# A change to a kernel

A Trainium2 kernel in raw Bass. Each change is traced through the code before it is run; then its result is given, and at the end why.

## The inputs

From the reference program:

~~~python
D_MODEL = 2048
BATCH = 1
SEQ = 256
DEPTH = 1
MIX_WIDTH = D_MODEL
MLA_WIDTH = D_MODEL // 2
HGRN_WIDTH = MIX_WIDTH - MLA_WIDTH
MLA_HEADS = 8
MLA_V_DIM = MLA_WIDTH // MLA_HEADS
MLA_NOPE_DIM = 128
MLA_ROPE_DIM = 64
MLA_Q_RANK = D_MODEL // 4
MLA_KV_RANK = D_MODEL // 8
ROPE_BASE = 10000.0
Q_BLOCK = 128
HGRN_HEADS = 8
HGRN_KEY_DIM = 128
HGRN_VAL_DIM = HGRN_WIDTH // HGRN_HEADS
HGRN_QK_WIDTH = HGRN_HEADS * HGRN_KEY_DIM
HGRN_CHUNK = 64
D_FF = 4 * D_MODEL
NORM_EPS = 1e-6
N_MOD = 6
IN_WIDTH = MLA_Q_RANK + MLA_KV_RANK + MLA_ROPE_DIM + 3 * HGRN_QK_WIDTH + 2 * HGRN_WIDTH
GRID_W = 64
WIN_R = 8
WIN_C = 16
ATTN_HEADS = 8
HEAD_DIM = 128
D_ATTN = ATTN_HEADS * HEAD_DIM
D_CONV = D_MODEL // 2
CONV_WIDTH = 31
CONV_PAD = CONV_WIDTH // 2
D_FF_2 = -(-8 * D_MODEL // (3 * 256)) * 256
EPS = 1e-6
IN_SPLITS = [D_ATTN, D_ATTN, D_ATTN, D_CONV, D_CONV, D_MODEL, D_MODEL]
N_IN = sum(IN_SPLITS)
_drawn_inputs = setup_inputs
def setup_inputs(seed=0):
    out = dict(first_inputs(seed))
    for name, value in second_inputs(seed + 1).items():
        if name != "x":
            out[name + "_2"] = value
    return out
def setup_inputs(seed=0):
    import zlib
    import numpy as np
    out = dict(_drawn_inputs(seed))
    spreads = {}
    factors = {'post_mix_g': 2.77,
     'pre_mlp_g': 2.831,
     'post_mlp_g': 2.819,
     'q_norm_g': 8.0,
     'kv_norm_g': 5.683,
     'hgrn_norm_g': 12.739,
     'hgrn_lb_logits_fwd': 3.093,
     'hgrn_lb_logits_bwd': 3.414,
     'rpb_2': 2.677,
     'conv_ln_b_2': 3.74,
     'b_dw_2': 2.782}
    for name, (base, spread) in spreads.items():
        noise = np.random.default_rng([zlib.crc32(name.encode()), seed]).standard_normal(out[name].shape)
        drawn = base * np.exp(spread * noise) if base else spread * noise
        out[name] = __import__('jax').numpy.asarray(drawn.astype(out[name].dtype))
    for name, factor in factors.items():
        out[name] = (out[name] * factor).astype(out[name].dtype)
    return out
~~~

## The kernel

This version passes the check below. Parts that the changes do not touch are left out, as marked.

~~~python
from contextlib import ExitStack
import numpy as np
import concourse.bass as bass
from concourse import mybir
F32 = mybir.dt.float32
F32R = mybir.dt.float32r
I32 = mybir.dt.int32
U8 = mybir.dt.uint8
ALU = mybir.AluOpType
ACT = mybir.ActivationFunctionType
AX = mybir.AxisListType
P = 128
T = 256
D = 2048
DT = D // P
HEADS = 8
KT = 4
CW = 256
NK = 2
NW = 512
SLOTS = 4
MW = 1024
PAIRS = 1, 2, 2, 2, 1
BLOCKS = len(PAIRS)
FIRST_PAIR = [sum(PAIRS[:b]) for b in range(BLOCKS)]
WIDTH = [2 * P * n for n in PAIRS]
PIECE_ROWS = [4 // n for n in PAIRS]
PIECES = [DT // r for r in PIECE_ROWS]
PIECE_OF = [(b, p) for b in range(BLOCKS) for p in range(PIECES[b])]
FIRST_PIECE = [sum(PIECES[:b]) for b in range(BLOCKS)]
SHIFT_OPS = [sum(PIECE_ROWS[b] for b, _ in PIECE_OF[:n]) for n in range(len(PIECE_OF) + 1)]
OPENING_GROUPS = 2 * DT // 8
MOD_SLOTS = 4
# ... lines 34 to 36 left out
EPS = 1e-6
Q_RANK, KV_RANK, ROPE = 512, 256, 64
D_FF, D_FF2 = 8192, 5632
N_MOD = 6
MLA_SCALE = 192 ** -0.5
NA_SCALE = 128 ** -0.5
GRID_W, WIN_C, WIN_R, GRID_ROWS = 64, 16, 8, 4
RPB_H, RPB_W = 2 * WIN_R - 1, 2 * WIN_C - 1
TAPS = 31
PAD = TAPS // 2
LEVELS = [1, 2, 4, 8, 16, 32, 64]
NARROW = 5
# ... lines 49 to 52 left out
VECTORS = [("c", 16), ("b_mod", 96), ("pre_mix_g", 16), ("post_mix_g", 16), ("pre_mlp_g", 16),
# ... lines 54 to 56 left out
           ("conv_ln_g_2", 8), ("conv_ln_b_2", 8), ("w_dw_2", 8 * TAPS)]
COLUMN, _at = {}, 0
for _name, _rows in VECTORS:
# ... lines 60 to 66 stand in the diff
C_STRIPS = C_HEAD + STRIP + 1
C_COLS = C_STRIPS + 1
def constants():
    c = np.zeros((P, C_COLS), np.float32)
    c[:, C_IDENT:C_IDENT + P] = np.eye(P)
    half = ROPE // 2
    for first in (0, ROPE):
# ... lines 74 to 86 left out
    masks = np.zeros((P, 2, NARROW, STRIP // 2), np.int32)
# ... lines 88 to 94 left out
         "tokens_part": 0, "tokens_add": 0, "tokens_raw": 0}
LATENT_ORDER = 2, 6, 0, 4, 1, 5, 3
# ... lines 97 to 103 stand in the diff
FIRST_LO = {1: (6, 7), 2: (6, 7), 3: (6, 7), 4: (3, 3)}
ROPE_AT = (0, 0), (0, 3), (1, 3)
FIRST_CHUNK = 12
class Packed:
    def __init__(self, source, panels, width=CW, col0=0, row_tiles=DT, depth=KT):
        self.source, self.panels, self.width, self.col0 = source, panels, width, col0
        self.row_tiles, self.depth = row_tiles, min(depth, row_tiles)
        self.n_chunks = row_tiles // self.depth
    def lay_out(self, w):
        cut = w[0, :, self.col0:self.col0 + self.panels * self.width]
        tiles = cut.reshape(self.n_chunks, self.depth, P, self.panels, self.width)
# ... lines 115 to 141 left out
    pieces = []
    for block, p in PIECE_OF:
# ... lines 144 to 150 left out
    def __init__(self, packed, w, act, row_tile=0, row_tiles=DT, panel0=0, tiles=(0, P), out=None,
                 kind="plain", tmp=None):
        self.packed, self.w, self.act, self.row_tile, self.row_tiles = packed, w, act, row_tile, row_tiles
        self.panel0, self.width, self.tiles, self.out, self.kind = panel0, packed.width, tiles, out, kind
        self.tmp = tmp
        self.by_token = kind.startswith("tokens")
        assert packed.depth == min(NK if self.by_token else KT, row_tiles) and row_tile % packed.depth == 0
        self.chunks = [(k, packed.depth) for k in range(0, row_tiles, packed.depth)]
# ... lines 159 to 161 left out
    def __init__(self, name, iters, body, side=(), outer=False):
        self.name, self.iters, self.body, self.side = name, iters, body, list(side)
        self.chunks = [(b, k0, kn) for b, (lin, _, _) in enumerate(body) for k0, kn in lin.chunks]
        if outer:
            self.chunks.sort(key=lambda c: c[1])
        self.n_chunks = len(self.chunks)
        self.n_panels = len(body)
        self.slot_uses = [sum(j % SLOTS == s for j in range(self.n_chunks)) for s in range(SLOTS)]
# ... lines 170 to 172 left out
    pieces = 0
    for ph in phases:
        ph.piece0 = pieces
# ... lines 176 to 178 left out
    chunks, uses, panels, extras, halves = 0, list(uses), 0, 0, 0
    last = [None] * SLOTS
    for ph in phases:
        ph.chunk0, ph.use0, ph.panel0, ph.extra0, ph.half0 = chunks, list(uses), panels, extras, halves
        ph.last_before = list(last)
        for s in range(SLOTS):
            uses[s] += ph.slot_uses[s] * ph.iters
        ph.n_extra = sum(EXTRA[lin.kind] for lin, _, _ in ph.body)
# ... lines 187 to 197 left out
def build(nc, d, out):
    ctx = ExitStack()
    with ctx:
        at = [-(-nc.sbuf_base // 32) * 32]
        SBUF_END = nc.sbuf_usable_end
        def place(name, shape, dt, offset=None):
            size = int(np.prod(shape[1:])) * {F32: 4, F32R: 4, I32: 4, U8: 1}[dt]
            size = -(-size // 32) * 32
            if offset is None:
                offset = at[0]
                at[0] += size
            assert offset + size <= SBUF_END, (name, offset, size)
            return nc.alloc_sbuf_tensor_at(name, shape, dt, offset=offset)
        def sem(name):
            return ctx.enter_context(nc.semaphore(name))
# ... lines 213 to 217 left out
        x_at = at[0]
        x_tok = place("x_tok", [P, 2, D], F32)
        acts_at = at[0]
        acts = place("acts", [P, DT, 2, T], F32R)
        big = at[0]
        at[0] += BIG_BYTES
        half_sum = place("half_sum", [P, 2, 2, T], F32)
        cols = place("cols", [P, N_COLUMNS], F32)
        consts = place("consts", [P, C_COLS], F32)
        masks = place("masks", [P, 2, NARROW, STRIP // 2], U8)
        ones = place("ones", [P, P], F32)
        silu_c = place("silu_c", [P, 2 * DT], F32)
        mods = place("mods", [P, N_MOD * DT], F32)
        gains = place("gains", [P, DT], F32)
        lb = place("lb", [P, 4, HEADS], F32)
        ring = place("ring", [P, 4, T], F32)
# ... lines 234 to 239 stand in the diff
        y_sums = place("y_sums", [P, 2, D // NW], F32)
        x_sums = place("x_sums", [P, 2, D // NW], F32)
        y_root = place("y_root", [P, 2], F32)
        mean_x = place("mean_x", [P, 2], F32)
        parts = place("parts", [P, 2, 2, D // NW], F32)
        whole = place("whole", [P, 2, 2], F32)
        x_root = place("x_root", [P, 2], F32)
        y_before = place("y_before", [P, 2], F32)
# ... lines 248 to 256 stand in the diff
        mod_w = place("mod_w", [P, MOD_SLOTS, MW], F32, big + 72 * size_tile)
        scale_rows = mod_acc[:, 1, 0:NW]
# ... lines 259 to 264 stand in the diff
        hf = place("hf", [P, HEADS, T], F32, x_at + 8 * size_tile)
        a_off = place("a_off", [P, 2, HEADS, P], F32, x_at + 8 * size_tile)
# ... lines 267 to 303 left out
        bias = place("bias", [P, 2, HEADS, GRID_ROWS, GRID_W], F32, big + 72 * size_tile)
# ... lines 305 to 384 left out
        scale_used, shift_used, gains_ready = sem("scale_used"), sem("shift_used"), sem("gains_ready")
# ... lines 386 to 416 left out
        def opening_slot(n, section):
            slot = 2 * (n % 2) + 1 - section
            return (mod_more, slot, more_landed[slot]) if n % 4 >= 2 else (mod_w, slot, mod_landed[slot])
# ... lines 420 to 440 left out
            def __init__(self, sem_, base=0):
                self.sem, self.base = sem_, base
# ... lines 443 to 447 left out
        def count(name, steps):
            if name not in shared:
                shared[name] = [sem(name), 0]
            c = Count(*shared[name])
            shared[name][1] += steps
            return c
        class Split:
            def __init__(self, src, tiles, dst):
                self.src, self.tiles, self.dst = src, tiles, dst
                self.hi = count("split_hi", tiles // 2)
                self.lo = count("split_lo", tiles // 2)
        class Attention:
            def __init__(self, v_tok, prob, prob_t, dst, scale, bias=None, lag=1, paired=False):
                self.dst, self.paired = dst, paired
                self.steps = UNITS + lag + 2 if paired else ATT_STEPS
                self.lag, self.depth = lag, prob.shape[1]
                self.v_tok, self.prob, self.prob_t = v_tok, prob, prob_t
                self.scale, self.bias = scale, bias
                self.scores = count("att_scores", UNITS)
                self.biased = count("att_biased", UNITS if bias is not None else 0)
                self.maxed = count("att_maxed", 2 * UNITS)
                self.exped = count("att_exped", UNITS)
                self.inverted = count("att_inverted", UNITS)
                self.normed = count("att_normed", UNITS)
                self.turned = count("att_turned", UNITS)
                self.moved = count("att_moved", UNITS)
                self.out = count("att_out", HEADS)
                self.hi = count("att_hi", HEADS)
                self.lo = count("att_lo", HEADS)
# ... lines 477 to 497 left out
        class Tokens:
            def __init__(self, y, row, gain=None, partial=False, row_landed=None, stream=True, expand=False):
                self.y, self.row, self.gain, self.partial, self.stream = y, row, gain, partial, stream
                self.expand = expand
                self.row_mm = count("row_mm", 1 if row_landed is None else 0)
                self.row_moved = count("row_moved", 4 if row_landed is None else 0)
                self.row_ready = self.row_moved(4) if row_landed is None else (row_landed, 16)
                self.first_half = count("first_half", 1)
                self.half_added = count("y_half_added", 1 if partial else 0)
                self.squared = count("y_squared", 8)
                self.weighed = count("y_weighed", 5 if partial else 4)
                self.stat = count("y_stat", 5)
                self.added = count("x_added", 8)
# ... lines 511 to 527 stand in the diff
        o_2 = Tokens(y_2, row_2, partial=True, row_landed=row_2_landed)
        t_3 = Turn(x_tok, column("mix_pre_g_2", 0, DT), halves=1, of=o_2)
        att2 = Attention(v2_tok, prob2, prob2_t, heads_2, NA_SCALE, bias, lag=2)
# ... lines 531 to 549 left out
            return o.added((ADDED if o.expand else ADDED_LATE).index((half, quarter)) + 1)
# ... lines 551 to 561 stand in the diff
        diag_mm, diag_moved = map(sem, ("diag_mm", "diag_moved"))
        ho_stat, ln_stat = Count(sem("ho_stat")), Count(sem("ln_stat"))
        level_mm, level_selected, level_updated, level_placed, off_mm, off_moved = map(
# ... lines 565 to 578 left out
        gate_ready, out_stored = map(sem, ("gate_ready", "out_stored"))
        bias_rows, raw_rows = (t[:].rearrange("p s h i c -> p (s h i c)").rearrange("p (g n c) -> p g n c", n=8, c=GRID_W)
                               for t in (bias, bias_raw))
        block = ctx.enter_context(nc.Block())
        @block.sync
        def _(sp):
            def load_x():
                for half in range(2):
                    sp.dma_start(x_tok[:, half, :], d["x"][0, half * P:(half + 1) * P, :]).then_inc(x_loads, 16)
# ... lines 588 to 597 left out
            def chunk(ph, it, j, first):
# ... lines 599 to 601 left out
                if free is not None:
                    sp.wait_ge(lo_ready, free)
                slot = j % SLOTS
                to = wide[0][:, slot, 0:kn, 0:lin_.width] if lin_.by_token else w_raw[:, slot, 0:kn, 0:lin_.width]
                sp.dma_start(to, lin_.rows(p0 + it * stride, k0).rearrange("p (k n) -> p k n", k=kn)
                             ).then_inc(landed[slot], 16)
# ... lines 608 to 611 left out
            def side(ph, it, n, section, r, i):
                slot = (ph.piece0 + n) % MOD_SLOTS
                if ph.piece0 + n >= MOD_SLOTS:
                    sp.wait_ge(side_products, piece_seq(ph, it, n) - (MOD_SLOTS - 1))
                else:
                    last_use = len(PIECE_OF) - 4 + slot // 2
                    if slot % 2 == 0:
                        sp.wait_ge(scale_used, last_use + 1)
                    else:
                        sp.wait_ge(shift_used, SHIFT_OPS[last_use + 1])
# ... lines 622 to 632 stand in the diff
                    for piece in early_pieces(ph, j):
                        side(ph, 0, *piece)
                    if ph.name == "w_oa" and j == 12:
                        sp.wait_ge(ho_mm, HEADS)
# ... lines 637 to 643 left out
            for g in range(8):
                half, quarter = divmod(g, 4)
                cut = slice(quarter * NW, (quarter + 1) * NW)
                sp.wait_ge(*o_4.added(g + 1))
                sp.dma_start(out[0, half * P:(half + 1) * P, cut], y_4[:, half, cut]).then_inc(out_stored, 16)
# ... lines 649 to 658 stand in the diff
                lin_, p0, _ = ph.body[b]
# ... lines 660 to 669 left out
            for k in range(DT):
                if k >= 4:
                    pool.wait_ge(*t_2.lo(k - 3))
                pool.wait_ge(*t_2.hi(k + 1))
                pool.tensor_scalar(ring[:, k % 4, :], acts[:, k, 0, :].bitcast(F32), tile[:, c0 + k:c0 + k + 1], None,
                                   ALU.subtract).then_inc(t_2.ring.sem, 1)
# ... lines 676 to 679 left out
            pool.dma_start(row_2[:, :], gate_row[0:1, :].to_broadcast([P, D])).then_inc(row_2_landed, 16)
# ... lines 681 to 696 left out
        def _(pe):
# ... lines 698 to 833 left out
            def beside(ph, j, first):
# ... lines 835 to 875 left out
                if ph.name == "up_0" and first and j < 2:
                    turn(turns[ph.name], range(4 * j + 8, 4 * j + 12))
# ... lines 878 to 888 stand in the diff
                    mm = pe.matmul(ps[i * STRIP:(i + 1) * STRIP, 4, :], ones[:, 0:STRIP],
# ... lines 890 to 896 left out
            def keep_warm(bank, n):
                for _ in range(n):
# ... lines 899 to 918 stand in the diff
                if block:
# ... lines 920 to 925 left out
                for i in range(tiles):
                    mm = pe.matmul(ps[:, 7, i:i + 1], scale_rows[:, i * P:(i + 1) * P],
                                   consts[:, C_STRIPS:C_STRIPS + 1], start=False, stop=True, skip_group_check=True)
                if block == BLOCKS - 1:
# ... lines 930 to 969 stand in the diff
                        kept = BLOCK_CHUNKS[block - 2] - len(INSIDE[block - 1]) if block >= 2 else 0
# ... lines 971 to 982 left out
            def turn_latent():
# ... lines 984 to 986 left out
                for k in range(7):
                    for half in range(2):
                        src = q_tok[:, half, k * P:(k + 1) * P] if k < 4 else \
# ... lines 990 to 1148 left out
        def _(act):
# ... lines 1150 to 1246 left out
            def latent_scale():
                act.wait_ge(lat_stat, 4)
                for b, (tok, rank) in enumerate(((q_tok, Q_RANK), (kv_tok, KV_RANK))):
                    for half in range(2):
                        act.activation(tok[:, half, 0:rank], tok[:, half, 0:rank], ACT.Identity,
                                       scale=lat_root[:, b, half:half + 1]).then_inc(lat_scaled, 1)
            def latent_high():
                act.wait_ge(lat_turned, 1)
                for k in LATENT_ORDER:
                    src = ps[:, k % 4, k // 4 * T:(k // 4 + 1) * T]
                    if k == 6:
                        act.copy(kr, src).then_inc(kr_moved, 1)
                    else:
                        act.activation(lat[:, k, 0, :], src, ACT.Identity, scale=latent_gain(k)).then_inc(lat_hi, 1)
            def keep_rows(n):
                act.wait_ge(rows_summed, n)
                act.wait_ge(mod_mm, OPENING_GROUPS + 2 * (n - 1))
                act.copy(mod_rows[:, :], ps[:, 4, :]).then_inc(rows_kept, 1)
            def keep_row(o):
                for i in range(4):
                    act.wait_ge(*o.row_mm(1))
                    act.copy(o.row[:, i * NW:(i + 1) * NW], ps[:, 4 + i, :]).then_inc(o.row_moved.sem, 1)
            def pieces():
# ... lines 1270 to 1282 stand in the diff
                if o.expand:
                    act.wait_ge(*o.power(7 if half else 6))
                if o.partial:
# ... lines 1286 to 1289 left out
                    src = o.y[:, half, b * NW:(b + 1) * NW]
                else:
# ... lines 1292 to 1295 left out
                    src = ps[:, 2 * bank_pair(ph, b) + half, :]
                act.activation(square, src, ACT.Square,
                               accum_out=y_sums[:, half, b:b + 1]).then_inc(o.squared.sem, 1)
            def scale_half(o, t, half, quarter):
                act.wait_ge(*t.stat(3 * half + 3))
                act.wait_ge(*added_at(o, half, quarter))
                cut = slice(quarter * NW, (quarter + 1) * NW)
                act.activation(t.xh[:, half, cut], x_tok[:, half, cut], ACT.Identity,
                               scale=x_root[:, half:half + 1]).then_inc(t.scaled.sem, 1)
# ... lines 1305 to 1330 left out
            def root(ap, stat, half=0):
                act.wait_ge(*stat(3 * half + 1))
                act.activation(ap, ap, ACT.Sqrt).then_inc(stat.sem, 1)
# ... lines 1334 to 1357 left out
            def beside(ph, it, j, first):
# ... lines 1359 to 1396 left out
                if ph.name == "att_o":
                    if 2 <= j <= 5:
                        for k in (2 * j - 4, 2 * j - 3):
                            act.wait_ge(ln_center, k + 1)
                            act.activation(cb[:, k, :], zc[:, k, :], ACT.Square).then_inc(ln_sq, 1)
# ... lines 1402 to 1407 left out
                    if j in (12, 13):
                        for k in range(4 * j - 48, 4 * j - 44):
                            act.wait_ge(ln_norm, k + 1)
                            act.activation(cb[:, k, :], zc[:, k, :], ACT.Sigmoid,
                                           bias=column("conv_ln_b_2", k)).then_inc(ln_sig, 1)
# ... lines 1413 to 1417 left out
                if ph.name == "conv_o" and j in (5, 7, 9, 11):
                    act.wait_ge(extra, ph.extra0 + j - 3)
# ... lines 1420 to 1465 stand in the diff
                    act.wait_ge(opening_mm, block)
                act.copy(scale_rows[:, 0:WIDTH[block]], ps[:, 6, 0:WIDTH[block]]).then_inc(row_out, 1)
            def after_opening():
                token_squares(phases[0], 2)
            def forget_step(j):
# ... lines 1471 to 1479 left out
                if j in (34, 35, 38, 39):
# ... lines 1481 to 1484 left out
                    for h in range(4 * quad, 4 * quad + 4):
                        act.activation(f[:, h, :], f[:, h, :], ACT.Identity, scale=lb[:, 2 * i + 1, h:h + 1],
                                       bias=lb[:, 2 * i, h:h + 1]).then_inc(f_done, 1)
# ... lines 1488 to 1534 left out
            def load_root():
                act.activation(spare[:, 1:2], spare[:, 0:1], ACT.Sqrt)
# ... lines 1537 to 1597 left out
        def _(dve):
# ... lines 1599 to 1682 left out
                w = cols[:, bass.ds(tile + (COLUMN["w_dw_2"] + tap * HEADS), 1)]
# ... lines 1684 to 1749 left out
            def token_evict(ph, b):
# ... lines 1751 to 1765 left out
                else:
# ... lines 1767 to 1770 left out
                    dve.wait_ge(*o.squared(2 * b + 1))
# ... lines 1772 to 1777 left out
            def weigh(o, b):
# ... lines 1779 to 1784 left out
                else:
                    to = o.y[:, :, cut]
                    dve.wait_ge(*o.squared(2 * b + 2))
                dve.tensor_tensor(to, o.y[:, :, cut],
                                  o.row[:, cut].rearrange("p (o n) -> p o n", o=1).to_broadcast([P, 2, NW]),
                                  ALU.mult).then_inc(o.weighed.sem, 1)
# ... lines 1791 to 1797 stand in the diff
                dve.scalar_tensor_tensor(o.row[:, min(b, 2) * NW:(min(b, 2) + 1) * NW], weighed(o, half, b), 2.0 / D, x_tok[:, half, b * NW:(b + 1) * NW], ALU.mult,
                                         ALU.mult, accum_out=parts[:, half, 0, b:b + 1]).then_inc(o.crossed.sem, 1)
            def stream_root(o, t, half):
# ... lines 1801 to 1808 left out
                dve.tensor_scalar(x_root[:, half:half + 1], mean_x[:, half:half + 1], 0.0, EPS, ALU.max,
                                  ALU.add).then_inc(t.stat.sem, 1)
            def inverse_root(sums, ap, stat, squared):
                dve.wait_ge(*squared(8))
                link(dve.tensor_reduce(mean_x[:, :], sums[:, :, :], AX.X, ALU.add))
                link(dve.tensor_scalar(mean_x[:, :], mean_x[:, :], 1.0 / D, None, ALU.mult))
                dve.tensor_scalar(ap, mean_x[:, :], EPS, None, ALU.add).then_inc(stat.sem, 1)
                invert_root(ap, stat)
            def output_sums(o):
                dve.wait_ge(*o.squared(6))
# ... lines 1819 to 2041 left out
            def take_mods(before, bank):
                dve.wait_ge(mod_mm, before + 2)
                at_ = 8 * before
                turned = ps[:, bank, :].rearrange("p (i j s) -> p j i s", j=STRIPS, s=STRIP)[:, :, :, 0]
                to, less = (c.rearrange("p (j i) -> p j i", j=STRIPS)
                            for c in (mods[:, at_:at_ + DT], column("b_mod", at_, DT)))
                dve.tensor_tensor(to, turned, less, ALU.add).then_inc(mods_done, 2)
                dve.wait_ge(mods_done, before + 2)
# ... lines 2050 to 2059 stand in the diff
                        take_block(block - 1)
                    if block == 1:
# ... lines 2062 to 2064 left out
                    for p in range(n):
                        if (block, p) == (1, APPLIED_BEHIND):
                            apply_block(0)
# ... lines 2068 to 2077 stand in the diff
                                if at_piece == p:
                                    remainder(phases[0], 0, 3 * FIRST_PAIR[block - 1] + c)
                        if 0 < block < BLOCKS:
                            for c, at_piece in enumerate(FIRST_LO[block]):
                                if at_piece == p:
                                    remainder(phases[0], 0, 3 * FIRST_PAIR[block] + c)
# ... lines 2084 to 2091 stand in the diff
                tile, slot, arrived = opening_slot(n, 0)
                dve.wait_ge(arrived, 16 * (n // 4 + 1))
# ... lines 2094 to 2105 left out
            def take_block(block):
                t0, tiles = 2 * FIRST_PAIR[block], 2 * PAIRS[block]
# ... lines 2108 to 2122 left out
                dve.scalar_tensor_tensor(gains[:, k], mods[:, DT + t0:DT + t0 + tiles], 1.0,
                                         column("pre_mix_g", t0, tiles), ALU.add, ALU.mult).then_inc(gains_ready, 1)
                dve.wait_ge(gains_ready, block + 1)
# ... lines 2126 to 2143 stand in the diff
                        dve.tensor_tensor(lb[:, 2 * i, :], column(name, 0, HEADS), column(name, HEADS, HEADS),
                                          ALU.subtract).then_inc(lb_diff, 1)
# ... lines 2146 to 2214 left out
            def level_update(step):
# ... lines 2216 to 2218 left out
                late, early = 1 - way, way
# ... lines 2220 to 2232 left out
            def rope_angles(part):
                c1 = 6.28125
                c2 = float(np.float32(np.floor((TWO_PI - c1) * 2 ** 21) / 2 ** 21))
                c3 = TWO_PI - c1 - c2
# ... lines 2237 to 2242 stand in the diff
                    return
# ... lines 2244 to 2253 left out
            def rope(i):
# ... lines 2255 to 2260 left out
                turned = ps[:, 4 + i, 0:n * T].rearrange("p (h t) -> p h t", t=T)
                sin, cos = (cos_sin[:, k:k + 1, :].to_broadcast([P, n, T]) for k in (1, 0))
                dve.tensor_tensor(rot[:, 0:n, :], turned, sin, ALU.mult).then_inc(rot_done, 1)
# ... lines 2264 to 2297 left out
def follow_stream(eng, phases, split, evict, hooks, beside, opening=None, boundary=None, boundaries=()):
# ... lines 2299 to 2326 left out
    before = None
    for ph, after in zip(phases, [*phases[1:], None]):
# ... lines 2329 to 2332 left out
                run(ph, it, False, (ph, it - 1, last, False), after)
# ... lines 2334 to 2354 stand in the diff
def kernel(**inputs):
    import concourse.bacc as bacc
# ... lines 2357 to 2365 stand in the diff
    apart = {"w_uq": w_uq, "w_ukv": heads.transpose(0, 1, 3, 2, 4).reshape(1, KV_RANK, -1)}
    for name, packed in packed_weights().items():
        arrays[f"in_{name}"] = packed.lay_out(apart.get(packed.source, inputs[packed.source]))
# ... lines 2369 to 2376 left out
~~~

## The check

Each version is built for the chip and then run in the instruction-level simulator with its race detector on. The run must end, and the outputs must be finite and agree with the reference within bounds. A version can fail by a data race, a semaphore race, a deadlock, NaN or inf, wrong values, a read of memory that it has not written, or a refusal by the build. The simulator fills memory that was never written with NaN and refuses most reads of bytes that still belong to an earlier tile. The race detector takes semaphore waits and drains, with what follows from them, as order. Queue order serves between TensorE's matmuls and transposes, except in the row-tile case below; on another engine it does not order a compute instruction's write after an earlier compute instruction's read, whatever the distance. It also counts as data races, when nothing orders them, two engines on one PSUM bank and 32-partition quadrant, reads included; two matmuls from different row tiles of one tiling mode into one bank and quadrant; and two Pool instructions in which different Q7 cores both read or both write the same 16 partitions, the cores being counted from each operand's start partition. A wait on an engine's compute instruction covers its earlier compute instructions. Most reads of SBUF or PSUM bytes last written under another tensor's name are refused, padding included.

## Change 1, to the kernel above

~~~diff
--- before.py
+++ after.py
@@ -60,7 +60,6 @@
     COLUMN[_name] = _at
     _at += _rows
 N_COLUMNS = _at
-V_TILES = -(-N_COLUMNS // P)
 C_IDENT, C_RT, C_WIN, C_FREQ, C_HEAD = 0, 128, 256, 320, 321
 STRIP = 32
 STRIPS = P // STRIP
@@ -97,7 +96,7 @@
 LATENT_ROUNDED = {2: 1, 0: 3, 4: 3, 1: 5, 5: 5, 3: 6}
 BLOCK_CHUNKS = [3 * n for n in PAIRS]
 KEPT = 2
-EARLY_TURNS = 2
+WARM_BEHIND = 2
 APPLIED_BEHIND = 2
 INSIDE = {1: (2, 4, 7), 2: (1, 2, 4, 6, 7), 3: (1, 2, 4, 6, 7), 4: (1, 2, 3, 3)}
 LATER_LO = {1: (3, 5), 2: (0, 1, 3, 5), 3: (0, 1, 3, 5), 4: (0, 1, 3, 3), 5: (0,)}
@@ -234,6 +233,7 @@
         rstd = place("rstd", [P, T], F32)
         small = place("small", [P, 16, 4], F32)
         spare = place("spare", [P, 2], F32)
+        eps = place("eps", [P, 1], F32)
         square = ring[:, 0:2, :].rearrange("p k t -> p (k t)")
         gate_col = place("gate_col", [P, DT], F32)
         lat_root = place("lat_root", [P, 2, 2], F32)
@@ -248,9 +248,7 @@
         size_tile = T * 4
         ps = ctx.enter_context(nc.psum_tensor("ps", [P, 8, 512], F32))
         ident = consts[:, C_IDENT:C_IDENT + P]
-        v_rows = place("v_rows", [P, V_TILES, P], F32, big + 2 * D * 4)
-        masks_i = place("masks_i", [P, NARROW * STRIP], I32, big + (2 * D + V_TILES * P) * 4)
-        x_diag = place("x_diag", [P, 2, P], F32, big + 24 * size_tile)
+        masks_i = place("masks_i", [P, NARROW * STRIP], I32, big + 2 * D * 4)
         x_turned = place("x_turned", [P, DT, T], F32, big + 48 * size_tile)
         mod_acc_2 = place("mod_acc_2", [P, 2, MW], F32, big + 48 * size_tile)
         mod_acc = place("mod_acc", [P, 2, MW], F32, big + 64 * size_tile)
@@ -259,6 +257,7 @@
         mod_more = place("mod_more", [P, MOD_SLOTS, MW], F32, big)
         tmp_up = place("tmp_up", [P, 2, 2, T], F32, big + 88 * size_tile)
         lat = place("lat", [P, 6, 2, T], F32R, x_at)
+        x_squares = place("x_squares", [P, DT, T], F32, x_at)
         a_diag = place("a_diag", [P, HEADS, 2, P], F32, x_at)
         a_units = a_diag[:].rearrange("p h s t -> p (h s) t")
         a_near = square.rearrange("p (u t) -> p u t", t=STRIP)
@@ -511,17 +510,17 @@
                 self.crossed = count("y_crossed", 8 if expand else 0)
                 self.power = count("w_squared", 8 if expand else 0)
         class Turn:
-            def __init__(self, xh, gain, shift=None, parked=None, halves=2, of=None):
-                self.xh, self.gain, self.shift, self.parked, self.of = xh, gain, shift, parked, of
+            def __init__(self, xh, gain, shift=None, halves=2, of=None):
+                self.xh, self.gain, self.shift, self.of = xh, gain, shift, of
                 self.squared = count("x_squared", 8 if halves == 1 else 0)
                 self.stat = count("x_stat", 3 * halves)
-                self.scaled = count("xh_scaled", 0 if of is not None else 2 if halves == 1 else 8)
+                self.scaled = count("xh_scaled", 0 if of is not None else 8)
                 self.turned = count("xh_turned", DT)
                 self.ring = count("h_ring", DT if shift else 0)
                 self.hi = count("h_high", DT)
                 self.lo = count("h_low", DT)
         row_3_landed, row_4_landed = sem("row_3_landed"), sem("row_4_landed")
-        t_1 = Turn(x_tok, gains, (mods, 0), x_turned, 1)
+        opening_ring, opening_hi, opening_lo = map(sem, ("opening_ring", "opening_hi", "opening_lo"))
         att1 = Attention(v1_tok, prob1, prob1_t, att_out, MLA_SCALE, lag=3, paired=True)
         o_1 = Tokens(y_1, row_1, gate_col, True, expand=True)
         t_2 = Turn(xh_1, gains, (mods, 3 * DT))
@@ -551,11 +550,12 @@
         def streamed(t, half, quarter):
             return t.scaled(2 * quarter + half + 1) if t.of is None else added_at(t.of, half, quarter)
         dve_chain = sem("dve_chain")
-        loads = sem("loads")
-        const_set, cols_turned, cols_moved, x_parked = map(
-            sem, ("const_set", "cols_turned", "cols_moved", "x_parked"))
+        const_set, cols_landed, consts_landed, masks_landed = map(
+            sem, ("const_set", "cols_landed", "consts_landed", "masks_landed"))
+        x_turned_landed = [sem(f"x_turned_landed{q}") for q in range(4)]
+        xt_squared, xt_folded, xt_summed, xt_root, xt_scaled = map(
+            sem, ("xt_squared", "xt_folded", "xt_summed", "xt_root", "xt_scaled"))
         x_loads = sem("x_loads")
-        late_loads = sem("late_loads")
         c_sig, c_silu = map(sem, ("c_sig", "c_silu"))
         lb_diff, lb_sig, f_sig, lb_done, f_done, k_done, ksum_done, q_done = map(
             sem, ("lb_diff", "lb_sig", "f_sig", "lb_done", "f_done", "k_done", "ksum_done", "q_done"))
@@ -622,11 +622,14 @@
                 col = (section - 2) * D + i * MW
                 sp.dma_start(mod_w[:, slot, :], w_mod[bass.ds(it * (2 * P) + r * P, P), col:col + MW]
                              ).then_inc(mod_landed[slot], 16)
-            for n, (block, p) in enumerate(PIECE_OF):
+            def load_turned_x():
+                for q in range(4):
+                    sp.dma_start(x_turned[:, 4 * q:4 * q + 4, :].rearrange("p k t -> p (k t)"),
+                                 d["x_turned"][:, 4 * q * T:4 * (q + 1) * T]).then_inc(x_turned_landed[q], 16)
+            load_turned_x()
+            for block, p in PIECE_OF:
                 opening_piece(block, p, 1)
                 opening_piece(block, p, 0)
-                if n == 0:
-                    load_x()
             for ph in phases[1:]:
                 for j in range(ph.n_chunks):
                     chunk(ph, 0, j, True)
@@ -649,10 +652,8 @@
             sp.wait_ge(out_stored, 8 * 16)
         @block.gpsimd
         def _(pool):
-            pool.dma_start(masks_i[:, :], d["masks"]).then_inc(late_loads, 16)
-            for dst, src in vector_loads(d, v_rows, early=False):
-                pool.dma_start(dst, src).then_inc(late_loads, 16)
             pool.dma_start(pos_i[:, :], d["positions"][0:1, :].to_broadcast([P, T])).then_inc(pos_landed, 16)
+            pool.dma_start(masks_i[:, :], d["masks"]).then_inc(masks_landed, 16)
             ph = phases[0]
             for j in range(ph.n_chunks):
                 b, k0, kn = ph.chunks[j]
@@ -878,11 +879,6 @@
                 if ph.name == "att_o" and j == 5:
                     pe.wait_ge(ln_fold, 2)
                     pe.matmul(ps[:, 5, 0:T], ones[:, :], folded[:, 1, :], start=True, stop=True).then_inc(ln_mm, 1)
-            def turn_vectors(tiles):
-                for t in tiles:
-                    rows = min(P, N_COLUMNS - t * P)
-                    pe.transpose(ps[:, 4 + t // 4, (t % 4) * P:(t % 4) * P + rows], v_rows[0:rows, t, :],
-                                 consts[0:rows, C_IDENT:C_IDENT + rows]).then_inc(cols_turned, 1)
             def sum_rows(acc):
                 sums = acc[:].rearrange("p g n -> p (g n)")
                 for i in range(STRIPS):
@@ -899,20 +895,25 @@
                     pe.matmul(ps[:, bank, 128:384], ident, consts[:, C_IDENT:C_IDENT + 2 * P], start=True, stop=True,
                               skip_group_check=True)
             def scale_piece(block, p):
-                n = FIRST_PIECE[block] + p
                 w, rows = WIDTH[block], PIECE_ROWS[block]
-                tile, slot, arrived = opening_slot(n, 1)
-                pe.wait_ge(arrived, 16 * (n // 4 + 1))
-                if p == 0 and block:
+                together = STRIPS // rows
+                if p % together < together - 1:
+                    return
+                first = p - together + 1
+                if first == 0 and block:
                     pe.wait_ge(row_out, block)
-                for k in range(rows):
-                    turn, strip = divmod(rows * p + k, STRIPS)
-                    c = DT + rows * p + k
+                for at_piece in range(first, p + 1):
+                    n = FIRST_PIECE[block] + at_piece
+                    pe.wait_ge(opening_slot(n, 1)[2], 16 * (n // 4 + 1))
+                for strip in range(STRIPS):
+                    tile, slot, _ = opening_slot(FIRST_PIECE[block] + first + strip // rows, 1)
+                    k = strip % rows
+                    c = DT + rows * first + strip
                     mm = pe.matmul(ps[strip * STRIP:(strip + 1) * STRIP, 6, 0:w],
                                    silu_c[:, c:c + 1].to_broadcast([P, STRIP]),
-                                   tile[:, slot, k * w:(k + 1) * w], start=turn == 0,
-                                   stop=turn == DT // STRIPS - 1, skip_group_check=True)
-                mm.then_inc(scale_used, 1)
+                                   tile[:, slot, k * w:(k + 1) * w], start=first == 0,
+                                   stop=rows * first == DT - STRIPS, skip_group_check=True)
+                mm.then_inc(scale_used, together)
             def block_columns(block):
                 tiles = 2 * PAIRS[block]
                 pe.wait_ge(shift_used, SHIFT_OPS[FIRST_PIECE[block] + PIECES[block]])
@@ -930,40 +931,27 @@
                     mm.then_inc(mod_mm, OPENING_GROUPS)
                 else:
                     mm.then_inc(opening_mm, 1)
-            def turn_x(half):
-                pe.wait_ge(*t_1.scaled(2))
-                for quarter in range(4):
-                    if half:
-                        pe.wait_ge(x_parked, quarter + 1)
-                    for i in range(4):
-                        k = 4 * quarter + i
-                        mm = pe.matmul(ps[:, quarter, i * P:(i + 1) * P], t_1.xh[:, half, k * P:(k + 1) * P],
-                                       x_diag[:, half, :], start=True, stop=True)
-                    mm.then_inc(t_1.turned.sem, 2)
+            def sum_squares():
+                pe.wait_ge(xt_folded, 4)
+                for k in range(2):
+                    mm = pe.matmul(ps[:, 3, 0:T], ones[:, :], x_squares[:, k, :], start=k == 0, stop=k == 1)
+                mm.then_inc(xt_summed, 1)
             def opening_chunk(block, c):
                 ph, j = phases[0], 3 * FIRST_PAIR[block] + c
-                pe.wait_ge(*t_1.lo(ph.chunks[j][1] + 2))
-                if j == 0:
-                    pe.wait_ge(x_parked, 8)
-                if j < 3:
-                    pe.wait_ge(cols_moved, V_TILES)
+                pe.wait_ge(opening_lo, ph.chunks[j][1] + 2)
                 token_chunk(ph, j)
             def start():
-                pe.wait_ge(loads, 16 * N_EARLY)
-                turn_vectors([0])
-                pe.wait_ge(const_set, 2)
-                pe.wait_ge(cols_moved, 1)
+                pe.wait_ge(consts_landed, 16)
+                pe.wait_ge(const_set, 3)
                 pe.wait_ge(c_silu, 1)
                 for p in range(PIECES[0]):
                     scale_piece(0, p)
-                    if p == 1:
-                        pe.wait_ge(late_loads, 16 * N_LATE)
-                        turn_vectors(range(1, V_TILES))
-                    if p == EARLY_TURNS:
-                        turn_x(0)
+                    if p == 0:
+                        sum_squares()
+                    if p == WARM_BEHIND:
+                        keep_warm(7, 3)
                 keep_warm(7, 4)
                 block_columns(0)
-                turn_x(1)
                 for block in range(1, BLOCKS):
                     n = PIECES[block]
                     for p in range(n):
@@ -1270,13 +1258,6 @@
                 for i in range(8):
                     quarter, half = divmod(i, 2)
                     yield i, half, slice(quarter * NW, (quarter + 1) * NW)
-            def turn_norm(t):
-                for i, half, cut in pieces():
-                    if i:
-                        act.wait_ge(*t.squared(i))
-                    act.activation(square, x_tok[:, half, cut], ACT.Square,
-                                   accum_out=x_sums[:, half, i // 2:i // 2 + 1]).then_inc(t.squared.sem, 1)
-                root(x_root[:, :], t.stat)
             def square_last(o, ph, half):
                 b = ph.n_panels - 1
                 act.wait_ge(*o.squared(2 * b + half))
@@ -1420,46 +1401,36 @@
                     split_tiles(s_merged, j - 5, j - 3)
                 if ph.name == "in_qk" and first and j == 4:
                     act.activation(cb[:, 4:8, :], cb[:, 4:8, :], ACT.Sigmoid).then_inc(cb_sig, 1)
-            def move_vectors(tiles):
-                for t in tiles:
-                    rows = min(P, N_COLUMNS - t * P)
-                    act.wait_ge(cols_turned, tiles[-1] + 1)
-                    act.copy(cols[:, t * P:t * P + rows],
-                             ps[:, 4 + t // 4, (t % 4) * P:(t % 4) * P + rows]).then_inc(cols_moved, 1)
             def start():
-                for dst, src in vector_loads(d, v_rows, early=True):
-                    act.dma_start(dst, src).then_inc(loads, 16)
-                act.dma_start(consts[:, :], d["consts"]).then_inc(loads, 16)
-                move_vectors([0])
-                act.wait_ge(cols_moved, 1)
+                act.dma_start(cols[:, :], d["columns"]).then_inc(cols_landed, 16)
+                act.dma_start(consts[:, :], d["consts"]).then_inc(consts_landed, 16)
+                act.wait_ge(cols_landed, 16)
                 act.activation(silu_c[:, 0:DT], column("c", 0, DT), ACT.Sigmoid).then_inc(c_sig, 1)
-                act.wait_ge(x_loads, 32)
-                turn_norm(t_1)
-                move_vectors(range(1, V_TILES))
-                park_x(0)
+                for q in range(4):
+                    act.wait_ge(x_turned_landed[q], 16)
+                    act.activation(x_squares[:, 4 * q:4 * q + 4, :], x_turned[:, 4 * q:4 * q + 4, :],
+                                   ACT.Square).then_inc(xt_squared, 1)
+                act.wait_ge(const_set, 3)
+                load_root()
+                act.wait_ge(xt_summed, 1)
+                act.activation(rstd[:, :], ps[:, 3, 0:T], ACT.Sqrt, scale=1.0 / D, bias=eps[:, :]).then_inc(xt_root, 1)
                 scale_row(0)
                 round_chunk(phases[0], 0, 0, True)
-                park_x(1)
-                act.wait_ge(x_parked, 8)
                 for block in range(BLOCKS):
                     if block:
                         for c in range(KEPT):
                             round_chunk(phases[0], 0, 3 * FIRST_PAIR[block] + c, True)
                         scale_row(block)
+                    act.wait_ge(xt_scaled, block + 1)
                     act.wait_ge(gains_ready, block + 1)
                     for k in range(2 * FIRST_PAIR[block], 2 * (FIRST_PAIR[block] + PAIRS[block])):
                         act.activation(acts[:, k, 0, :], x_turned[:, k, :], ACT.Identity, scale=gains[:, k:k + 1],
-                                       bias=mods[:, k:k + 1]).then_inc(t_1.hi.sem, 1)
+                                       bias=mods[:, k:k + 1]).then_inc(opening_hi, 1)
                     for c in range(KEPT if block else 1, BLOCK_CHUNKS[block]):
                         round_chunk(phases[0], 0, 3 * FIRST_PAIR[block] + c, True)
                     if block == ROPE_AT[-1][0]:
                         act.wait_ge(angles, 2)
                         act.activation(cos_sin[:, :, :], ang[:, 0:2, :], ACT.Sin).then_inc(sines, 1)
-            def park_x(half):
-                for quarter in range(4):
-                    act.wait_ge(*t_1.turned(8 * half + 2 * quarter + 2))
-                    act.copy(x_turned[:, 4 * quarter:4 * quarter + 4, half * P:(half + 1) * P],
-                             ps[:, quarter, :].rearrange("p (i t) -> p i t", i=4)).then_inc(x_parked, 1)
             def scale_row(block):
                 act.wait_ge(scale_used, FIRST_PIECE[block] + PIECES[block])
                 if block:
@@ -1791,7 +1762,7 @@
             def cross(o, b, half):
                 last = b == D // NW - 1
                 if o is o_1 and b == 0 and half == 0:
-                    dve.wait_ge(x_loads, 64)
+                    dve.wait_ge(x_loads, 32)
                 if 2 * b + half:
                     dve.wait_ge(*o.crossed(2 * b + half))
                 dve.wait_ge(*o.weighed(4 + half if last else b + 1))
@@ -2050,10 +2021,13 @@
             def start():
                 dve.memset(spare[:, :], 1.0).then_inc(const_set, 1)
                 dve.memset(ones[:, :], 1.0).then_inc(const_set, 1)
+                dve.memset(eps[:, :], EPS).then_inc(const_set, 1)
+                dve.wait_ge(cols_landed, 16)
                 dve.wait_ge(c_sig, 1)
                 dve.tensor_tensor(silu_c[:, DT:2 * DT], silu_c[:, 0:DT], column("c", 0, DT),
                                   ALU.mult).then_inc(c_silu, 1)
                 dve.wait_ge(c_silu, 1)
+                fold_squares()
                 for block in range(BLOCKS + 1):
                     n = PIECES[block] if block < BLOCKS else 1
                     if block:
@@ -2068,10 +2042,11 @@
                         if block < BLOCKS:
                             shift_piece(block, p)
                         if (block, p) == (0, 1):
-                            inverse_root(x_sums, x_root[:, :], t_1.stat, t_1.squared)
-                            for half in range(2):
-                                dve.tensor_scalar(x_diag[:, half, :], ident, x_root[:, half:half + 1], None,
-                                                  ALU.mult).then_inc(t_1.scaled.sem, 1)
+                            dve.wait_ge(xt_root, 1)
+                            dve.reciprocal(rstd[:, :], rstd[:, :]).then_inc(xt_root, 1)
+                            dve.wait_ge(xt_root, 2)
+                        if block < BLOCKS and p == (1 if block == 0 else 0):
+                            scale_x(block)
                         if block:
                             done = BLOCK_CHUNKS[block - 1] - len(LATER_LO[block])
                             for c, at_piece in enumerate(LATER_LO[block], done):
@@ -2084,8 +2059,25 @@
                         if (block, p) in ROPE_AT:
                             rope_angles(ROPE_AT.index((block, p)))
                         if (block, p) == (1, 4):
-                            dve.wait_ge(late_loads, 16 * N_LATE)
+                            dve.wait_ge(masks_landed, 16)
                             link(dve.tensor_copy(masks[:].rearrange("p a l t -> p (a l t)"), masks_i[:, :]))
+            def fold_squares():
+                dve.wait_ge(xt_squared, 2)
+                dve.tensor_tensor(x_squares[:, 0:4, :], x_squares[:, 0:4, :], x_squares[:, 4:8, :],
+                                  ALU.add).then_inc(xt_folded, 1)
+                dve.wait_ge(xt_squared, 4)
+                dve.tensor_tensor(x_squares[:, 8:12, :], x_squares[:, 8:12, :], x_squares[:, 12:16, :],
+                                  ALU.add).then_inc(xt_folded, 1)
+                dve.wait_ge(xt_folded, 2)
+                dve.tensor_tensor(x_squares[:, 0:4, :], x_squares[:, 0:4, :], x_squares[:, 8:12, :],
+                                  ALU.add).then_inc(xt_folded, 1)
+                dve.wait_ge(xt_folded, 3)
+                dve.tensor_tensor(x_squares[:, 0:2, :], x_squares[:, 0:2, :], x_squares[:, 2:4, :],
+                                  ALU.add).then_inc(xt_folded, 1)
+            def scale_x(block):
+                k = slice(2 * FIRST_PAIR[block], 2 * (FIRST_PAIR[block] + PAIRS[block]))
+                root = rstd[:].rearrange("p (o t) -> p o t", o=1).to_broadcast([P, 2 * PAIRS[block], T])
+                dve.tensor_tensor(x_turned[:, k, :], x_turned[:, k, :], root, ALU.mult).then_inc(xt_scaled, 1)
             def shift_piece(block, p):
                 n = FIRST_PIECE[block] + p
                 width, rows = WIDTH[block], PIECE_ROWS[block]
@@ -2126,18 +2118,17 @@
             def apply_block(block):
                 t0 = 2 * FIRST_PAIR[block]
                 tiles = range(t0, t0 + 2 * PAIRS[block])
-                if block == 0:
-                    dve.wait_ge(x_parked, 5)
-                else:
-                    dve.wait_ge(*t_1.lo(t0))
+                dve.wait_ge(xt_scaled, block + 1)
+                if block:
+                    dve.wait_ge(opening_lo, t0)
                 for k in tiles:
                     dve.tensor_scalar(ring[:, k % 4, :], x_turned[:, k, :], gains[:, k:k + 1], mods[:, k:k + 1],
-                                      ALU.mult, ALU.add).then_inc(t_1.ring.sem, 1)
+                                      ALU.mult, ALU.add).then_inc(opening_ring, 1)
                 for k in tiles:
-                    dve.wait_ge(*t_1.ring(k + 1))
-                    dve.wait_ge(*t_1.hi(k + 1))
+                    dve.wait_ge(opening_ring, k + 1)
+                    dve.wait_ge(opening_hi, k + 1)
                     dve.tensor_tensor(acts[:, k, 1, :], ring[:, k % 4, :], acts[:, k, 0, :].bitcast(F32),
-                                      ALU.subtract).then_inc(t_1.lo.sem, 1)
+                                      ALU.subtract).then_inc(opening_lo, 1)
             def forget_step(j):
                 if j == 29:
                     for i, name in enumerate(("hgrn_lb_logits_fwd", "hgrn_lb_logits_bwd")):
@@ -2237,6 +2228,7 @@
                 magic = 12582912.0
                 if part == 0:
                     dve.wait_ge(pos_landed, 16)
+                    dve.wait_ge(consts_landed, 16)
                     link(dve.tensor_copy(ang[:, 1, :], pos_i[:, :]))
                     link(dve.tensor_scalar(ang[:, 1, :], ang[:, 1, :], consts[:, C_FREQ:C_FREQ + 1], None, ALU.mult))
                     link(dve.tensor_copy(ang[:, 0, :], ang[:, 1, :]))
@@ -2334,21 +2326,14 @@
         before = (ph, ph.iters - 1, last, ph.iters == 1)
 def chunk_ids(ph, b):
     return [j for j, (bb, _, _) in enumerate(ph.chunks) if bb == b]
-def vector_loads(d, v_rows, early):
-    for name, rows in VECTORS:
-        src = d[name].rearrange("a (r p) -> (a r) p", p=P) if name != "w_dw_2" else \
-            d[name][0].rearrange("j (r p) -> (j r) p", p=P)
-        done = 0
-        while done < rows:
-            tile, at_row = divmod(COLUMN[name] + done, P)
-            n = min(rows - done, P - at_row)
-            if early == (tile == 0):
-                yield v_rows[at_row:at_row + n, tile, :], src[done:done + n, :]
-            done += n
-N_VECTOR_LOADS = sum((COLUMN[n] + r - 1) // P - COLUMN[n] // P + 1 for n, r in VECTORS)
-N_EARLY_VECTORS = sum(COLUMN[n] < P for n, _ in VECTORS)
-N_EARLY = 1 + N_EARLY_VECTORS
-N_LATE = 1 + N_VECTOR_LOADS - N_EARLY_VECTORS
+def vector_columns(inputs):
+    rows = []
+    for name, n in VECTORS:
+        a = inputs[name] if name != "w_dw_2" else inputs[name][0]
+        rows.append(np.asarray(a).reshape(n, P))
+    return np.ascontiguousarray(np.concatenate(rows, 0).T)
+def turned_x(x):
+    return np.ascontiguousarray(x[0].T.reshape(DT, P, T).transpose(1, 0, 2)).reshape(P, DT * T)
 INPUTS = ["x", "positions", "rpb_2"]
 ROWS = ["mix_post_g_2", "ffn_post_g_2"]
 MIRRORED = "rpb_2",
@@ -2357,9 +2342,10 @@
     from concourse.bass_utils import run_bass_kernel_spmd
     nc = bacc.Bacc("TRN2", target_bir_lowering=False, num_devices=1)
     arrays, d = {}, {}
-    for name in INPUTS + ROWS + [n for n, _ in VECTORS]:
+    for name in INPUTS + ROWS:
         arrays[f"in_{name}"] = np.ascontiguousarray(inputs[name][..., ::-1] if name in MIRRORED else inputs[name])
     arrays["in_consts"], arrays["in_masks"] = constants()
+    arrays["in_columns"], arrays["in_x_turned"] = vector_columns(inputs), turned_x(inputs["x"])
     heads = inputs["w_uq"].reshape(1, Q_RANK, HEADS, P + ROPE)
     w_uq = np.concatenate([heads[..., :P].reshape(1, Q_RANK, -1), heads[..., P:].reshape(1, Q_RANK, -1)], 2)
     heads = inputs["w_ukv"].reshape(1, KV_RANK, HEADS, 2, P)
~~~

### Trace

1. Hunks in order.
- `V_TILES` goes. `EARLY_TURNS` becomes `WARM_BEHIND` = 2.
- New `eps` [P,1]. `v_rows` and `x_diag` go. `masks_i` moves to big+2·D·4. New `x_squares` at `x_at`.
- `Turn` loses `parked`, and `t_1` becomes `opening_ring/hi/lo`. New landing and `xt_*` semaphores.
- SP: `load_turned_x` in four DMAs, and the opening `load_x` goes. Pool: positions, then masks.
- PE: `turn_vectors` and `turn_x` go, `scale_piece` is batched, and `sum_squares` writes bank 3.
- ACT: loads `cols` and `consts`, then squares and a root. Its parking goes.
- DVE: `x_loads` 64→32, folds, reciprocal, `scale_x`, a new `apply_block` and a `consts_landed` wait.
- Host: `vector_columns`, `turned_x`.

2. Layout. `mod_more` is 4·1024·4 = 16384 bytes at big. `masks_i` begins at big+16384 and holds 5·32·4 = 640 bytes, so they are adjacent without overlap. `x_turned` covers big+48K to big+64K, and `mod_acc` starts at 64K. `x_squares` is 16·256·4 = 16384 bytes, exactly the size of `x_tok`. The permanent growth is one 32-byte slot.

3. Does the host data have the right order? `x[0].T.reshape(DT,P,T).transpose(1,0,2)` gives [p,k,t] = x[t, k·128+p], which is the layout the old parking produced. `vector_columns` concatenates the rows in `VECTORS` order and transposes to [128, N_COLUMNS], matching `COLUMN`. The `w_dw_2` rows run (j r), as before. This closes.

4. Squares. ACT waits `x_turned_landed[q]` at 16, one DMA per semaphore, then writes tiles 4q..4q+3 of `x_squares`. DVE folds at `xt_squared` ≥ 2 (tiles 0–7) and ≥ 4 (tiles 8–15). The third fold reads both results after `xt_folded` ≥ 2, and the fourth reads 0:4 after ≥ 3. Tiles 0 and 1 end with all sixteen tiles' squares. PE waits for 4 and adds the two with `ones`. Each fold is in place with element-for-element operands. The sum over D is complete.

5. Root. `ps[:, 3, 0:T]` is read by ACT after `xt_summed`, with scale 1/D and bias `eps`. Is `eps` written? Its memset is the third `const_set` increment and ACT waits for 3. The same wait covers `spare` for `load_root`, and PE's wait for 3 covers `ones`. DVE waits `xt_root` ≥ 1, takes the reciprocal, then waits for 2. The DVE increment cannot come before ACT's, so no wait has two possible satisfiers.

6. Does bank 3 meet the first token chunk? PE's first `opening_chunk` waits `opening_lo`, from DVE `apply_block(0)`, which follows `scale_x(0)`, which follows the wait on `xt_root`. ACT's read of bank 3 is therefore ordered before any later PE write there. The removed `x_parked` and `cols_moved` waits guarded evictions from banks that no longer happen.

7. `scale_x`. Block 0 runs at p=1, just after `xt_root` ≥ 2, and blocks 1–4 at p=0. It overwrites `x_turned`, whose other reader was ACT's square, and `xt_squared` ≥ 4 was already taken. That wait also orders DVE after the four DMAs. ACT reads a block after `xt_scaled` ≥ block+1, and `apply_block` waits for the same value. DVE does not write the tiles again.

8. `apply_block`. Block 1 covers tiles 2–5 and reuses ring slots 2,3,0,1. It waits `opening_lo` ≥ 2, the completion of the only earlier ring reads (tiles 0,1). Block 2 waits for 6, and block 4 (tiles 14,15) for 14. For block 0 no opening code uses the ring first: the old `square` user, `turn_norm`, is gone. The low parts wait on `opening_ring` and `opening_hi` ≥ k+1. These are dedicated semaphores, each incremented by one engine, so counts start at 0. The last chunk has k0=14 and needs 16, the total.

9. Batched `scale_piece`. `PIECE_ROWS` = 4,2,2,2,4, so `together` = 1,2,2,2,1, and `FIRST_PIECE` = 0,4,12,20,28. Block 1, p=0 returns; p=1 has first=0, waits for n=4 and n=5, and strips 0,1 use piece 4 while 2,3 use piece 5, k = 0,1,0,1. c = 16+0..3. At p=3, first=2 and c = 20..23, start false. At p=7, first=6, 2·6 = 12 = DT−4, so stop is set. Each quadrant gets one start and its four rows. Block 0 reduces to the old form. The matmuls use all 128 contraction rows, so strips are column tiles of one row tile.

10. Can slot reuse deadlock? Slots repeat every four pieces, so loading n needs piece n−4 consumed, `scale_used` ≥ n−3. When PE wants the pair (n, n+1), `scale_used` is already n, and loading n+1 needs n−2. That holds. DVE's piece n needs SP past that wait; for even n this now requires pair (n−4, n−3), so PE must reach position n−3. PE's chunks before then must not need DVE at n or later. For block 0's chunks, `apply_block(0)` runs before shift piece 6; pieces 4 and 5 need only `scale_used` ≥ 2, already met by block 0's pieces. In block 2, PE's chunks at 1,2 take low parts that `FIRST_LO` makes in block 1, and those at 4,6,7 take ones that `LATER_LO` makes at 0,1,3; DVE at 3 needs PE at about 0. PE's printed waits leave margin; part of the PE loop is left out. All `FIRST_PIECE` values are even, so pairs never straddle blocks.

11. Row bank. The wait `row_out` ≥ block moved to p=1 in paired blocks, where the first bank 6 write now is. ACT's `scale_row` waits `scale_used` ≥ 12 after block 1, reached at p=7. The side loader's values 29 and 30 are below the total 32. These counts hold.

12. Startup cycle? SP issues x first with no wait. ACT's squares need `cols_landed` and x. PE's p=0 needs `c_silu`, then `sum_squares` needs the folds, which DVE does before any shift piece. DVE at (0,1) needs ACT's root, which needs PE only after p=0. No edge points back.

13. `keep_warm(7, 3)` reads `ident`, covered by `consts_landed` on PE, and uses bank 7 before `block_columns`, as the later `keep_warm(7, 4)` does. DVE waits `consts_landed` before `C_FREQ` and `masks_landed` before the masks copy. DVE waits `cols_landed` before its first column read, and ACT does too.

14. `x_loads`. The opening issued 32 and a later call brought 64; with one call left, 32 is the full count of two DMAs. The second call is left out, and its printed guard, the wait for `ho_mm`, is unaltered. After `x_squares`, the next printed writer at `x_at` is `lat`, behind `lat_turned` from PE, after PE's read and hence after the folds.

15. Left-out lines: the place of `pos_i`, now concurrent with an early write of `x_turned`, and the total number of semaphores, up by ten. Nothing printed shows a clash in either.

16. Weighing. No printed fault is found. The riskiest new access is the in-place `scale_x` on `x_turned`, closed by `xt_squared` ≥ 4 before it and `dve.wait_ge(xt_scaled, block + 1)` with ACT's twin after it. Next is bank 3's reuse, closed by the chain through `opening_lo`. The forecast is that the check passes, with a residue for the unseen places.

Verdict before the run: it passes the check (chance of passing: 84 in 100).

### Result

The version read memory that it had not written, or went out of bounds.

~~~text
RuntimeError: Attempt to read data for sbuf tensor mean_x_73 (id: 30) accessed memory that's uninitialized
~~~

## Trying a fix

The message names a read of `mean_x` (the suffix 73 and id 30 are labels) before any write. Before the change, `inverse_root(x_sums, x_root[:, :], t_1.stat, t_1.squared)` at opening piece (0, 1) left each token's mean square of `x` in both columns. The change deletes that call and forms the root in `rstd`, with tokens along the free dimension. `stream_root` still reads `mean_x`; its left-out lines likely add the `parts` sums to the old mean, so a memset would give wrong values. A repair has to supply the mean with tokens on partitions. `x_squares` still holds the folded squares, so two columns of bank 3 can take them. DVE may read that bank only after ACT's root. `x_sums` and `x_root` show no printed reader left stranded.

~~~diff
--- before.py
+++ after.py
@@ -936,4 +936,8 @@
                 for k in range(2):
                     mm = pe.matmul(ps[:, 3, 0:T], ones[:, :], x_squares[:, k, :], start=k == 0, stop=k == 1)
+                for half in range(2):
+                    for k in range(2):
+                        mm = pe.matmul(ps[:, 3, T + half:T + half + 1], x_squares[:, k, half * P:(half + 1) * P],
+                                       ones[:, 0:1], start=k == 0, stop=k == 1)
                 mm.then_inc(xt_summed, 1)
             def opening_chunk(block, c):
@@ -2044,4 +2048,5 @@
                         if (block, p) == (0, 1):
                             dve.wait_ge(xt_root, 1)
+                            dve.tensor_scalar(mean_x[:, :], ps[:, 3, T:T + 2], 1.0 / D, None, ALU.mult)
                             dve.reciprocal(rstd[:, :], rstd[:, :]).then_inc(xt_root, 1)
                             dve.wait_ge(xt_root, 2)
~~~

Each half's two matmuls sum all 2048 squares per token, and DVE writes both `mean_x` columns before any stream reads them. The groups close one after another; `xt_summed` covers them. `xt_root` at 1 keeps DVE's read of bank 3 behind ACT's, and at 2 covers the new write. `opening_lo` orders later bank writes. No count or space changes. The remaining risk is a later fault in left-out lines, such as another consumer of the removed opening. Chance of passing: 83 in 100.

The patched version passed the check.

The run confirms that every read of `mean_x` now meets written bytes and that the outputs agree with the reference; the patched version was not run on a chip. The patch cures the fault and keeps the change, at the price of four matmuls and one DVE instruction. What `stream_root` adds to the mean was a guess at left-out lines. The two hunks were tested only together.

## Why change 1 failed

The rule that decides is the check's own: memory must be written before it is read. Before the change the opening `inverse_root` protected the later streams, since its `tensor_reduce` and its multiply by `1.0 / D` filled the buffer on the way to the root. A chip raises no such refusal: it would likely use stale SBUF bytes as the x² term and normalise wrongly (not run).

The trace in hindsight. The forecast was wrong. The first lapse is an omission in step 1: its DVE line lists folds, reciprocal and `scale_x`, but not the deleted `inverse_root(x_sums, x_root[:, :], t_1.stat, t_1.squared)`. No later step visited it. Step 5's account of the new root holds, but it never asked what else the deleted call had left behind.

The printed body of `inverse_root` writes `mean_x[:, :]` twice, and `stream_root` reads `mean_x[:, half:half + 1]` later. `cross` forms a cross term with `x_tok`, a hint that the mean of x² has to come from elsewhere. Following each output of the deleted call to its readers would have raised the question, although the lines of `stream_root` that could have written the column first are left out.

Step 16's "No printed fault is found" falls with this. These counts hold on recounting: the pairs of `scale_piece`, the `opening_lo` values 2, 6 and 14, and the net ten semaphores (fifteen new, five removed).

To carry over. When a change replaces a computation and deletes a helper call, list every buffer the helper writes, scratch included, and search for later readers of each; here `mean_x` was both scratch for a root and, likely, the starting term of a later sum.
